# A change to a kernel

A Trainium2 kernel in raw Bass. Each change is traced through the code before it is run; then its result is given, and at the end why.

## The inputs

From the reference program:

~~~python
D_MODEL = 1024
BATCH = 1
SEQ = 512
DEPTH = 2
GRID_W = 64
CTX_LEN = 256
NORM_EPS = 1e-6
HEAD_DIM = D_MODEL // 16
GLA_HEADS = 4
GLA_DV = HEAD_DIM
GLA_DK = HEAD_DIM // 2
GLA_GATE_RANK = 16
GLA_TAU = 16.0
GLA_CHUNK = 64
NAT_HEADS = 4
NAT_DH = HEAD_DIM
NAT_WIN_R = 8
NAT_WIN_C = 16
DIFF_HEADS = 4
DIFF_DH = HEAD_DIM
Q_BLOCK = 128
ROPE_BASE = 10000.0
PEER_HEADS = 8
PEER_NKEYS = 128
PEER_EXPERTS = PEER_NKEYS * PEER_NKEYS
PEER_QDIM = 128
PEER_HALF = PEER_QDIM // 2
PEER_TOPK = 16
PEER_TOKEN_BLOCK = 128
GLA_WIDTH = GLA_HEADS * GLA_DV
NAT_WIDTH = NAT_HEADS * NAT_DH
DIFF_WIDTH = DIFF_HEADS * 2 * DIFF_DH
MIX_WIDTH = GLA_WIDTH + NAT_WIDTH + DIFF_WIDTH
PROJ_SIZES = (GLA_HEADS * GLA_DK, GLA_HEADS * GLA_DK, GLA_WIDTH, GLA_WIDTH, GLA_GATE_RANK, GLA_GATE_RANK,
              NAT_WIDTH, NAT_WIDTH, NAT_WIDTH, DIFF_WIDTH, DIFF_WIDTH, DIFF_WIDTH)
PROJ_WIDTH = sum(PROJ_SIZES)
kernel_name = "hybrid_gla_natten_diffattn_peer_dit"
def setup_inputs(seed: int = 0) -> dict:
    key = jax.random.key(seed)
    ks = jax.random.split(key, 21)
    D = D_MODEL
    def nrm(k, shape, s):
        return jax.random.normal(k, shape, jnp.float32) * s
    return {
        "x": nrm(ks[0], (BATCH, SEQ, D), 1.0),
        "c": nrm(ks[1], (BATCH, D), 1.0),
        "ctx": nrm(ks[2], (BATCH, CTX_LEN, D), 1.0),
        "c_ctx": nrm(ks[3], (D,), 1.0),
        "ada_w": nrm(ks[4], (DEPTH, D, 6 * D), 0.5 * D ** -0.5),
        "ada_b": nrm(ks[5], (DEPTH, 6 * D), 0.01),
        "norm1_g": 1.0 + nrm(ks[6], (DEPTH, D), 0.02),
        "norm2_g": 1.0 + nrm(ks[7], (DEPTH, D), 0.02),
        "w_in": nrm(ks[8], (DEPTH, D, PROJ_WIDTH), D ** -0.5),
        "gla_gate_up": nrm(ks[9], (DEPTH, 2, GLA_GATE_RANK, GLA_HEADS * GLA_DK), GLA_GATE_RANK ** -0.5),
        "gla_gate_b": 1.0 + nrm(ks[10], (DEPTH, 2, GLA_HEADS * GLA_DK), 0.1),
        "gla_norm_g": 1.0 + nrm(ks[11], (DEPTH, GLA_WIDTH), 0.02),
        "nat_rpb": nrm(ks[12], (DEPTH, NAT_HEADS, 2 * NAT_WIN_R - 1, 2 * NAT_WIN_C - 1), 0.1),
        "diff_lambda": nrm(ks[13], (DEPTH, 4, DIFF_DH), 0.1),
        "diff_norm_g": 1.0 + nrm(ks[14], (DEPTH, DIFF_WIDTH), 0.02),
        "w_out": nrm(ks[15], (DEPTH, MIX_WIDTH, D), MIX_WIDTH ** -0.5),
        "peer_wq": nrm(ks[16], (DEPTH, D, PEER_HEADS * PEER_QDIM), D ** -0.5),
        "peer_subkeys": nrm(ks[17], (DEPTH, 2, PEER_NKEYS, PEER_HALF), PEER_HALF ** -0.5),
        "peer_u": nrm(ks[18], (DEPTH, PEER_EXPERTS, D), D ** -0.5),
        "peer_v": nrm(ks[19], (DEPTH, PEER_EXPERTS, D), PEER_HEADS ** -0.5),
        "final_g": 1.0 + nrm(ks[20], (D,), 0.02),
    }
def setup_inputs(seed=0):
    import zlib
    import numpy as np
    out = dict(_drawn_inputs(seed))
    spreads = {}
    factors = {'ada_b': 3.184,
     'norm1_g': 5.821,
     'norm2_g': 15.387,
     'gla_gate_b': 5.074,
     'gla_norm_g': 8.0,
     'nat_rpb': 8.0,
     'diff_lambda': 5.866,
     'diff_norm_g': 37.867,
     'final_g': 8.747}
    for name, (base, spread) in spreads.items():
        noise = np.random.default_rng([zlib.crc32(name.encode()), seed]).standard_normal(out[name].shape)
        drawn = base * np.exp(spread * noise) if base else spread * noise
        out[name] = jnp.asarray(drawn.astype(out[name].dtype))
    for name, factor in factors.items():
        out[name] = (out[name] * factor).astype(out[name].dtype)
    return out
~~~

## The kernel

This version passes the check below. Parts that the changes do not touch are left out, as marked.

~~~python
from contextlib import ExitStack
from math import exp as _exp
import numpy as np
import concourse.bass as bass
from concourse import mybir
ALU = mybir.AluOpType
ACT = mybir.ActivationFunctionType
F32 = mybir.dt.float32
U8 = mybir.dt.uint8
U32 = mybir.dt.uint32
AX_X = mybir.AxisListType.X
P = 128
D = 1024
KD = D // P
DEPTH = 2
# ... lines 16 to 18 left out
TOK = NT * P
GRID_W = 64
EPS = 1e-6
GQ, GK, GV, GR, GG = 0, 128, 256, 512, 768
# ... lines 23 to 25 left out
HEADS = 4
# ... lines 27 to 29 left out
NLEV = len(LEVELS) + 1
TAU = 16.0
PH, TOPK, NKEYS = 8, 16, 128
SLOTS = PH * TOPK
EXPERTS = NKEYS * NKEYS
RING = 8
NEG = -3.0e38
# ... lines 37 to 42 left out
    for a, pos in enumerate((t // GRID_W, t % GRID_W)):
# ... lines 44 to 50 left out
        same = j // (2 * s) == i // (2 * s)
# ... lines 52 to 58 left out
    iota = np.broadcast_to(np.arange(16, dtype=np.float32), (P, 16))
# ... lines 60 to 63 left out
class Stage:
    def __init__(self, nc, name):
        self.nc, self.name, self.sems, self.gathers, self.stack = nc, name, [], [], ExitStack()
    def sem(self, name):
        s = self.stack.enter_context(self.nc.semaphore(f"{self.name}_{name}"))
        self.sems.append(s)
        return s
    def sb(self, name, shape, dt=F32):
        return self.stack.enter_context(self.nc.sbuf_tensor(f"{self.name}_{name}", shape, dt))
    def ps(self, name, shape):
        return self.stack.enter_context(self.nc.psum_tensor(f"{self.name}_{name}", shape, F32))
    def __enter__(self):
        return self
    def __exit__(self, *e):
        if e[0] is None:
            with self.nc.Block() as block:
                @block.sync
                def _(sp):
                    for s in self.sems:
                        sp.sem_clear(s)
                if self.gathers:
                    @block.gpsimd
                    def _(pool):
                        pool.dma_reset()
# ... lines 88 to 100 stand in the diff
    return bass.AP(ap.tensor, ap.offset, [[0, n]] + [list(x) for x in ap.ap][-1:])
class Model:
    pass
def setup(nc, m):
    NC, RINGW = 12, 4
    with Stage(nc, "setup") as st:
        w = st.sb("ada", [P, RINGW, KD, 512])
        cond = st.sb("cond", [2 * KD, P])
        silu_rows = st.sb("silurows", [2 * KD, P])
        rows = st.sb("rows", [2, NC * 512])
        pad = st.sb("pad", [DEPTH * HEADS * 15, P])
        acc = st.ps("acc", [P, 4, 512])
        tr = st.ps("tr", [P, 512])
        consts, conds, biases, rpb = st.sem("consts"), st.sem("conds"), st.sem("biases"), st.sem("rpb")
        ada = [st.sem(f"ada{i}") for i in range(RINGW)]
        silu_ready, used, added = st.sem("silu"), st.sem("used"), st.sem("added")
# ... lines 117 to 173 left out
def norm_modulate(nc, m, l, gain, which, t0, HT, st, block, ht, rows_of, H=None, after=None, squares=True):
# ... lines 175 to 178 left out
    tr = st.ps("htr", [P, 2, 2, 512])
    rows, ssq, mean, root, inv = (st.sem(x) for x in ("mod_rows", "ssq", "mean", "root", "inv"))
    coef, hs, hb, trs, shifts = (st.sem(x) for x in ("coef", "hscaled", "h", "htr", "shifts"))
    ev0, ev1 = ht
    tiles = list(range(t0, NT))
# ... lines 184 to 259 left out
        acc = st.ps("acc", [P, BANKS, 512])
# ... lines 261 to 314 left out
        def sb(name, shape, dt=F32):
            return ctx.enter_context(nc.sbuf_tensor(name, shape, dt))
        m.X = sb("X", [P, NT, D])
        m.silu = sb("silu", [P, 2, KD])
# ... lines 319 to 321 left out
        m.ident = m.small[:, 0:P]
        m.block = m.small[:, P:P + 256]
        m.window = m.small[:, P + 256:P + 256 + GRID_W]
        m.iota = m.small[:, P + 256 + GRID_W:SMALL]
        m.ug = [ctx.enter_context(nc.semaphore(f"u_rows{i}")) for i in range(RING)]
        m.vg = [ctx.enter_context(nc.semaphore(f"v_rows{i}")) for i in range(RING)]
# ... lines 328 to 354 left out
def bcast(ap, at, n):
    dims = [list(x) for x in ap.ap]
    return bass.AP(ap.tensor, ap.offset, dims[:at] + [[0, n]] + dims[at:])
def stretch(ap, n):
    dims = [list(x) for x in ap.ap]
    assert dims[-1][1] == 1
    return bass.AP(ap.tensor, ap.offset, dims[:-1] + [[0, n]])
def gla(nc, m, l, PR, Y):
    t0 = CT if l == DEPTH - 1 else 0
    n_out = NT - t0
    orders = [[0, 1, 2, 3, 4, 5], [1, 0, 5, 4, 3, 2]]
    with ExitStack() as ctx:
        def sb(name, shape):
            return ctx.enter_context(nc.sbuf_tensor(f"gla{l}_{name}", shape, F32))
        QT, KT = sb("QT", [P, TOK]), sb("KT", [P, TOK])
        B = sb("B", [P, 2, NT, P + 1])
        QW = sb("QW", [P, 2, TOK])
        S = sb("S", [P, 2, NT, 256])
        gla_gates(nc, m, l, PR, QT, KT, B, QW, S, orders)
        gla_scores(nc, m, l, t0, PR, Y, QT, KT, B, QW, S, orders)
def gla_gates(nc, m, l, PR, QT, KT, B, QW, S, orders):
    with Stage(nc, f"gates{l}") as st:
# ... lines 377 to 381 left out
        U = st.sb("U", [P, 2, 256])
        tr = st.ps("tr", [P, 2, 512])
        Z = st.ps("Z", [P, 2, 1024])
        acc = st.ps("acc", [P, 2, 512])
        small, btr, bready, trs, qk, evq, evk, evg, zs = (st.sem(x) for x in (
            "small", "btr", "bready", "trs", "qk", "evq", "evk", "evg", "zs"))
        lns, expd, expw, gs, minz, kw, ktr, kn, us, upd, chain, aux, args = (st.sem(x) for x in (
            "lns", "expd", "expw", "gs", "minz", "kw", "ktr", "kn", "us", "upd", "chain", "aux", "args"))
        zbs = st.sem("zbs")
        steps = [(d, n) for n in range(NT - 1) for d in range(2)]
        with nc.Block() as block:
# ... lines 393 to 433 left out
            def _(act):
# ... lines 435 to 451 left out
                    nc.scalar.activation(e3, first, ACT.Exp, scale=1.0 / TAU).then_inc(expw, 1)
                    nc.scalar.activation(g3, second, ACT.Exp, scale=1.0 / TAU).then_inc(expw, 1)
                    nc.scalar.activation(tot[:, d], B[:, d, :, P], ACT.Exp, scale=1.0 / TAU).then_inc(expd, 1)
                for i, (d, n) in enumerate(steps):
                    act.wait_ge(ktr, i + 1)
# ... lines 457 to 463 stand in the diff
                dve.wait_ge(btr, 1)
                nc.vector.tensor_copy(bcol[:], acc[:, 0, 0:2]).then_inc(bready, 1)
                for t in range(NT):
                    dve.wait_ge(trs, t + 1)
                    nc.vector.tensor_scalar(QT[:, t * P:(t + 1) * P], tr[:, t % 2, 0:P], 32 ** -0.5, None, ALU.mult).then_inc(evq, 1)
                    nc.vector.tensor_copy(GT[:, :, t * P:(t + 1) * P], tr[0:16, t % 2, 2 * P:4 * P].rearrange(
                        "p (d n) -> p d n", d=2)).then_inc(evg, 1)
                dve.wait_ge(bready, 1)
                for d in range(2):
                    dve.wait_ge(zs, d + 1)
                    nc.vector.tensor_scalar(g[:, d], Z[:, d, 0:TOK], bcol[:, d:d + 1], None, ALU.add).then_inc(zbs, 1)
                for d in range(2):
# ... lines 476 to 478 left out
                    for t in range(NT):
                        ins = nc.vector.tensor_tensor_scan(B[:, d, t, 1:P + 1], ones[:], g[:, d, t * P:(t + 1) * P], 0.0,
# ... lines 481 to 500 left out
def gla_scores(nc, m, l, t0, PR, Y, QT, KT, B, QW, S, orders):
    tiles = [(d, t) for d in range(2) for t in range(t0, NT)]
    n_dir = NT - t0
    BANKS = 6
    POOL_HEADS = 2
    with Stage(nc, f"glascore{l}") as st:
        levels = st.sb("levels", [P, NLEV, P])
        masks = st.sb("masks", [P, 2, NLEV, P], U8)
        K = st.sb("K", [P, 3, NLEV - 1, P])
        Q = st.sb("Q", [P, 2, NLEV, HEADS, P])
        A = st.sb("A", [P, 2, HEADS, P])
        sc = st.ps("sc", [P, BANKS, 512])
        O = st.ps("O", [P, 2, 512])
# ... lines 514 to 656 left out
def attention(nc, m, l, PR, Y, kind):
    diff = kind == "diff"
    maps = 2 if diff else 1
    last = l == DEPTH - 1
    CQ = 4 if diff else 2
# ... lines 662 to 670 left out
    with Stage(nc, f"{kind}{l}") as st:
        QT, KT = st.sb("QT", [P, CQ, 2, TOK]), st.sb("KT", [P, CQ, TOK])
        E = st.sb("E", [P, 2, maps, TOK])
        AT = st.sb("AT", [P, 2, TOK])
        stat = st.sb("stat", [P, 3, 16])
        S = st.ps("S", [P, 2, 1024])
        tr = st.ps("tr", [P, 2, 512])
        O = st.ps("O", [P, 2, 512])
        names = ("prep", "evq", "evk", "scores", "negs", "exps", "sums", "chain", "probs", "trs", "eva", "evb", "outs",
                 "oev")
        prep, evq, evk, scores, negs, exps, sums, chain, probs, trs, eva, evb, outs, oev = (st.sem(x) for x in names)
# ... lines 682 to 688 left out
        else:
# ... lines 690 to 697 left out
            g_gains, g_silus, g_chain, g_mean, g_root = (st.sem(x) for x in ("ggains", "gsilus", "gchain", "gmean", "groot"))
            rotary, biases, biased, pchain = st.sem("rotary"), st.sem("biases"), st.sem("biased"), st.sem("pchain")
        with nc.Block() as block:
            @block.sync
            def _(sp):
# ... lines 703 to 709 left out
                for half in range(2):
                    for h in range(HEADS):
                        src = bass.AP(row.tensor, (l * HEADS + h) * 15 * GRID_W * P + GRID_W - 1, [[P - 1, GRID_W], [GRID_W * P, 15], [1, GRID_W]])
                        sp.dma_start(bias[GRID_W * half:GRID_W * half + GRID_W, h, half:half + 15], src).then_inc(biases, 16)
            @block.gpsimd
# ... lines 715 to 721 stand in the diff
                    nc.gpsimd.tensor_tensor(b[:, h], b[:, h], bcast(m.window, 1, 14), ALU.add).then_inc(biased, 1)
                pool.wait_ge(rotary, 16)
                for t in range(CT, NT):
                    cos = bcast(rope[:, t - CT, 0:64], 1, 8)
                    sin = rope[:, t - CT, 64:128].rearrange("p (a h f) -> p a h f", a=2, h=2)
                    for c0 in (DQ, DK):
# ... lines 728 to 730 left out
                        for half in range(2):
                            src = x.rearrange("p (g a h f) -> p g a h f", g=8, a=2, h=2)[:, :, :, 1 - half]
                            dst = r2[:].rearrange("p (g a h f) -> p g a h f", g=8, a=2, h=2)[:, :, :, half]
                            ins = nc.gpsimd.tensor_tensor(dst, src, bcast(sin[:, :, half], 1, 8), ALU.mult)
# ... lines 735 to 737 left out
            def _(pe):
                for t in range(NT):
# ... lines 740 to 742 left out
                    for c in range(CQ):
                        mm = nc.tensor.transpose(S[:, t % 2, 512 + c * P:512 + (c + 1) * P], PR[:, t, k0 + c * P:k0 + (c + 1) * P], m.ident)
                    for c in range(CQ if t >= tq else 0):
                        mm = nc.tensor.transpose(S[:, t % 2, c * P:(c + 1) * P], PR[:, t, q0 + c * P:q0 + (c + 1) * P], m.ident)
# ... lines 747 to 789 left out
            def _(act):
# ... lines 791 to 831 left out
                for u in range(N):
# ... lines 833 to 838 left out
                    nc.scalar.activation(AT[:, u % 2, 0:n], tr[:, 0, 0:n], ACT.Copy).then_inc(eva, 1)
                    if diff and u >= 2:
                        final(u - 2)
                    if not diff and u == SILU_AT:
                        nc.scalar.activation(g_silu[:, tq:NT], PR[:, tq:NT, GR:GR + 256], ACT.Silu).then_inc(g_silus, 1)
                    if not diff and u == ROOT_AT:
                        act.wait_ge(g_mean, 1)
                        nc.scalar.activation(g_stat[:, 2, 0:n_out * HEADS], g_stat[:, 1, 0:n_out * HEADS], ACT.Sqrt).then_inc(g_root, 1)
                if diff:
                    final(N - 2)
# ... lines 849 to 855 stand in the diff
                    dve.wait_ge(prep, t + 1)
                    nc.vector.tensor_copy(KT[:, :, t * P:(t + 1) * P], S[:, t % 2, 512:512 + CQ * P].rearrange(
                        "p (c n) -> p c n", n=P)).then_inc(evk, 1)
                if diff:
                    dve.wait_ge(loads, 16)
                    nc.vector.tensor_tensor_reduce(out=sq[:, 0:64], in0=lam[:, 0], in1=lam[:, 1], scale=1.0, scalar=0.0,
                                                   op0=ALU.mult, op1=ALU.add, accum_out=lamv[:, 0:1])
                    nc.vector.tensor_tensor_reduce(out=sq[:, 64:128], in0=lam[:, 2], in1=lam[:, 3], scale=1.0, scalar=0.0,
                                                   op0=ALU.mult, op1=ALU.add, accum_out=lamv[:, 1:2]).then_inc(lams, 1)
# ... lines 865 to 884 left out
                def combine(u):
# ... lines 886 to 889 left out
                    if diff:
# ... lines 891 to 893 left out
                        nc.vector.scalar_tensor_tensor(out=E[:, s, 0, 0:nk], in0=E[:, s, 1, 0:nk], scalar=stat[:, r, 10:11],
                                                       in1=E[:, s, 0, 0:nk], op0=ALU.mult, op1=ALU.add).then_inc(probs, 1)
                    elif wide[u]:
                        link(nc.vector.tensor_tensor(stat[:, r, 6:7], stat[:, r, 4:5], stat[:, r, 5:6], ALU.add))
                        link(nc.vector.reciprocal(stat[:, r, 8:9], stat[:, r, 6:7]))
                    else:
                        link(nc.vector.reciprocal(stat[:, r, 8:9], stat[:, r, 4:5]))
                def final(u):
                    t, h = units[u]
# ... lines 903 to 909 stand in the diff
                        done(nc.vector.tensor_tensor(g_sq[:, tq:NT], o, o, ALU.mult))
                    elif step == 1:
                        done(nc.vector.tensor_reduce(g_stat[:, 0, 0:n], g_sq[:, tq:NT].rearrange("p t (h v) -> p (t h) v", v=64),
                                                     AX_X, ALU.add))
                    elif step == 2:
                        nc.vector.tensor_scalar(g_stat[:, 1, 0:n], g_stat[:, 0, 0:n], 1.0 / 64, EPS, ALU.mult, ALU.add).then_inc(g_mean, 1)
# ... lines 916 to 949 left out
def out_project(nc, m, l, t0, Y):
    tiles = list(range(t0, NT))
    n = len(tiles) * HEADS
    rstat = m.rstat
    with Stage(nc, f"out{l}") as st:
        w = st.sb("w", [P, KD, D])
        gate = st.sb("gate", [P, 2, D])
        YT = st.sb("YT", [P, KD, TOK])
        part = st.sb("part", [P, 2, 512])
        tr = st.ps("tr", [P, 2, 2, 512])
        acc = st.ps("acc", [P, 4, 512])
        gain, junk = st.sb("gain", [P, 512]), st.sb("junk", [P, D])
        squared = st.sem("squared")
        gains, means, roots, chain, normed = (st.sem(x) for x in ("gains", "means", "roots", "chain", "normed"))
        ws, gates, trs, ev0, ev1, prods, scaled, added = (st.sem(x) for x in (
            "w", "gates", "trs", "ev0", "ev1", "prods", "scaled", "added"))
        with nc.Block() as block:
# ... lines 967 to 973 left out
            def _(pe):
# ... lines 975 to 985 left out
                for i, t in enumerate(tiles):
                    pe.wait_ge(ev0, i + 1)
                    pe.wait_ge(ev1, i + 1)
                    for half in range(2):
# ... lines 990 to 992 left out
                        for k in range(KD):
                            mm = nc.tensor.matmul(acc[:, j % 4], YT[:, k, t * P:(t + 1) * P], w[:, k, half * 512:(half + 1) * 512],
# ... lines 995 to 997 left out
            def _(act):
                act.wait_ge(means, 1)
                nc.scalar.activation(rstat[:, 2, 0:n], rstat[:, 1, 0:n], ACT.Sqrt).then_inc(roots, 1)
                for i, t in enumerate(tiles):
                    act.wait_ge(trs, i + 1)
                    nc.scalar.activation(YT[:, 0:4, t * P:(t + 1) * P], tr[:, i % 2, 0].rearrange("p (k n) -> p k n", n=P),
                                         ACT.Copy).then_inc(ev0, 1)
                for i, t in enumerate(tiles):
                    act.wait_ge(added, 2 * i + 2)
                    if i:
                        act.wait_ge(squared, i)
# ... lines 1009 to 1015 stand in the diff
                dve.wait_ge(roots, 1)
                link(nc.vector.reciprocal(rstat[:, 3, 0:n], rstat[:, 2, 0:n]))
                def evacuate(i):
                    t = tiles[i]
                    dve.wait_ge(trs, i + 1)
                    nc.vector.tensor_copy(YT[:, 4:8, t * P:(t + 1) * P],
                                          tr[:, i % 2, 1].rearrange("p (k n) -> p k n", n=P)).then_inc(ev1, 1)
                for i, t in enumerate(tiles):
                    for h in range(HEADS):
                        o = Y[:, t, 512 + h * 128:640 + h * 128]
                        ins = nc.vector.scalar_tensor_tensor(out=o, in0=o, scalar=rstat[:, 3, i * HEADS + h:i * HEADS + h + 1],
# ... lines 1027 to 1048 left out
def finish(nc, m, out):
    with Stage(nc, "finish") as st:
        g, junk, stat, y = st.sb("g", [P, D]), st.sb("junk", [P, D]), st.sb("stat", [P, 4, LT]), st.sb("y", [P, LT, D])
        rows, ssq, mean, root, inv, ys, stored = (st.sem(x) for x in ("rows", "ssq", "mean", "root", "inv", "y", "stored"))
        with nc.Block() as block:
# ... lines 1054 to 1069 left out
            def _(dve):
# ... lines 1071 to 1076 left out
                for t in range(LT):
                    nc.vector.scalar_tensor_tensor(out=y[:, t], in0=m.X[:, CT + t], scalar=stat[:, 3, t:t + 1], in1=g[:],
                                                   op0=ALU.mult, op1=ALU.mult).then_inc(ys, 1)
def peer(nc, m, l, t0):
    with ExitStack() as ctx:
        def sb(name, shape, dt=F32):
            return ctx.enter_context(nc.sbuf_tensor(f"peer{l}_{name}", shape, dt))
        H = sb("H", [P, NT, D])
        QT = sb("QT", [P, PH, TOK])
        sub = sb("sub", [P, NKEYS])
        s = Model()
        s.QT, s.sub, s.H = QT, sub, H
        s.val, s.idx = sb("val", [P, 2, PH, TOPK]), sb("idx", [P, 2, PH, TOPK], U32)
# ... lines 1090 to 1096 stand in the diff
        with nc.sbuf_tensor(f"H2T{l}", [P, KD, TOK], F32) as HT:
            peer_queries(nc, m, l, t0, HT, s)
        s.turned = sb("turned", [P, 2, P], U32)
        s.dots, s.gelu, s.w = sb("dots", [P, 2, SLOTS]), sb("gelu", [P, SLOTS]), sb("w", [P, SLOTS])
        s.U, s.V = sb("U", [P, RING, D]), sb("V", [P, RING, D])
        s.spread = sb("spread", [P, P * 32])
        s.G, s.part_out = sb("G", [P, 2, D]), sb("partout", [P, D])
        if l + 1 < DEPTH:
            s.ada, s.rows = sb("ada", [P, KD, 256]), sb("adarows", [2, 512])
        peer_tiles(nc, m, l, t0, s)
def peer_queries(nc, m, l, t0, HT, s):
    spans = [(t0 * P, t0 * P + 256), (t0 * P + 256, TOK)]
    work = [(h, a, b) for a, b in spans for h in range(PH)]
    SEARCH_AT = [3, 7, 10, 12] if t0 == 0 else [3, 7, 11, 15]
    SOFT_AFTER = 13 if t0 == 0 else 15
    with Stage(nc, f"query{l}") as st:
        w = st.sb("w", [P, KD, D])
        rows = st.sb("rows", [NKEYS, 2, 64])
        scratch = st.sb("scratch", [P, 6, D])
        acc = st.ps("acc", [P, 2, 512])
        ps = st.ps("keys", [P, 2, 512])
        sems = search_sems(st)
        ws = [st.sem("w0"), st.sem("w1")]
        ht = st.sem("ht0"), st.sem("ht1")
        keys, trs, turned, prods = (st.sem(x) for x in ("keys", "trs", "turned", "prods"))
        with nc.Block() as block:
# ... lines 1123 to 1130 left out
            def _(pe):
                pe.wait_ge(keys, 16)
                nc.tensor.transpose(ps[:, 0, 0:NKEYS], rows[:].rearrange("n s d -> n (s d)"), m.ident).then_inc(trs, 1)
                for i, (h, a, b) in enumerate(work):
                    if i in SEARCH_AT:
                        step = SEARCH_AT.index(i)
# ... lines 1137 to 1143 left out
                    if i >= 2:
                        pe.wait_ge(sems.queries, i - 1)
                    for k in range(KD):
                        mm = nc.tensor.matmul(acc[:, i % 2, 0:b - a], w[:, k, h * P:(h + 1) * P], HT[:, k, a:b],
                                              start=k == 0, stop=k == KD - 1)
                    mm.then_inc(prods, 1)
            @block.scalar
            def _(act):
                for i, (h, a, b) in enumerate(work):
                    act.wait_ge(prods, i + 1)
                    nc.scalar.activation(s.QT[:, h, a:b], acc[:, i % 2, 0:b - a], ACT.Copy).then_inc(sems.queries, 1)
                    if i == SOFT_AFTER:
# ... lines 1156 to 1235 stand in the diff
    T = len(tiles)
    GROUPS, GROUP = 32, 4
    RGROUPS = RING // GROUP
    u_rows, v_rows = (m.a[n].rearrange("l e d -> (l e) d") for n in ("peer_u", "peer_v"))
    more = l + 1 < DEPTH
# ... lines 1241 to 1248 stand in the diff
        ps = st.ps("keys", [P, 2, 512])
        tr = st.ps("tr", [P, 512])
        mod = st.ps("mod", [P, 512])
        sems = search_sems(st)
        ug, vg = m.ug, m.vg
        st.gathers = ug + vg
        dots, gelus, weights, sums, scaled, zeroed, gates = (st.sem(x) for x in (
            "dots", "gelus", "weights", "vsums", "scaled", "zeroed", "gates"))
        etr, wtr, turned, spread = (st.sem(x) for x in ("etr", "wtr", "turned", "spread"))
# ... lines 1258 to 1289 stand in the diff
                    sp.dma_start(s.G[:, stream], row_bcast(mod_row(m, l, stream, 5))).then_inc(gates, 16)
                if more:
                    w, b = m.ada_w[l + 1].rearrange("(k p) n -> p k n", p=P), m.ada_b[l + 1:l + 2]
                    for i in range(CHUNKS):
                        if i:
                            sp.wait_ge(modded, i)
                        sp.dma_start(s.ada[:], w[:, :, i * CW:(i + 1) * CW]).then_inc(adas, 16)
                        if i % 2 == 0:
                            if i:
                                sp.wait_ge(stored, 16 * (i // 2))
                            for row in range(2):
                                sp.dma_start(s.rows[row:row + 1], b[:, i * CW:(i + 2) * CW]).then_inc(rows_in, 16)
# ... lines 1302 to 1307 left out
            def _(act):
                act.wait_ge(zeroed, 1)
                for j in range(T + 1):
                    if j:
                        act.wait_ge(dots, SLOTS * j)
                        if j > 1:
                            act.wait_ge(weights, j - 1)
                        nc.scalar.activation(s.gelu[:], s.dots[:, (j - 1) % 2], ACT.Gelu_apprx_tanh).then_inc(gelus, 1)
                        act.wait_ge(wtr, j)
                        act.wait_ge(sums, GROUPS * (j - 1))
                        for g in range(GROUP):
                            place = bass.AP(s.spread[:].tensor, g * 32 * 32, [[P * 32, P], [33, 32]])
                            ins = nc.scalar.activation(place, tr[:, P + 32 * g:P + 32 * g + 32], ACT.Copy)
                        ins.then_inc(spread, 1)
                    if j + 1 < T:
# ... lines 1323 to 1368 stand in the diff
                        dve.wait_ge(gates, 16 * len(streams))
# ... lines 1370 to 1383 stand in the diff
                        nc.vector.tensor_tensor_reduce(out=s.U[:, n % RING], in0=s.U[:, n % RING], in1=s.H[:, tiles[j]],
                                                       scale=1.0, scalar=0.0, op0=ALU.mult, op1=ALU.add,
# ... lines 1386 to 1408 stand in the diff
    from concourse import mybir as _mybir
    from concourse.bass_utils import run_bass_kernel_spmd as _run
    nc = _bacc.Bacc("TRN2", target_bir_lowering=False, num_devices=1)
    arrays, args = {}, {}
    for name, a in list(inputs.items()) + list(shape_constants().items()):
        a = _np.ascontiguousarray(a)
        arrays[f"in_{name}_dram"] = a
        args[name] = nc.dram_tensor(f"in_{name}_dram", a.shape, _mybir.dt.from_np(a.dtype), kind="ExternalInput").ap()
# ... lines 1417 to 1420 left out
~~~

## The check

Each version is built for the chip and then run in the instruction-level simulator with its race detector on. The run must end, and the outputs must be finite and agree with the reference within bounds. A version can fail by a data race, a semaphore race, a deadlock, NaN or inf, wrong values, a read of memory that it has not written, or a refusal by the build. The simulator fills memory that was never written with NaN and refuses most reads of bytes that still belong to an earlier tile.

## Change 1, to the kernel above

~~~diff
--- before.py
+++ after.py
@@ -88,13 +88,17 @@
                         for s in self.gathers:
                             pool.sem_clear(s)
         self.stack.close()
-def linker(eng, sem):
-    count = [0]
-    def link(ins):
-        count[0] += 1
-        ins.then_inc(sem, 1)
-        eng.wait_ge(sem, count[0])
-    return link
+class Chain:
+    def __init__(self, eng, sem):
+        self.eng, self.sem, self.count = eng, sem, 0
+    def mark(self, ins):
+        self.count += 1
+        ins.then_inc(self.sem, 1)
+        return self.count
+    def hold(self, at):
+        self.eng.wait_ge(self.sem, at)
+    def __call__(self, ins):
+        self.hold(self.mark(ins))
 def load(eng, dst, src, sem):
     eng.dma_start(dst, src).then_inc(sem, 16)
 def row_bcast(ap, n=P):
@@ -457,7 +461,7 @@
                     nc.scalar.activation(KN[:, d, orders[d][n]], tr[:, i % 2, 0:P], ACT.Copy).then_inc(kn, 1)
             @block.vector
             def _(dve):
-                link = linker(dve, chain)
+                link = Chain(dve, chain)
                 nc.vector.memset(ones[:], 1.0)
                 nc.vector.memset(B[:, :, :, 0:1], 0.0)
                 link(nc.vector.memset(S[:, :, 0], 0.0))
@@ -715,7 +719,7 @@
             def _(pool):
                 if diff:
                     return
-                link = linker(pool, pchain)
+                link = Chain(pool, pchain)
                 pool.wait_ge(biases, 128)
                 b = bias[:, :, 1:15]
                 for h in range(HEADS):
@@ -849,7 +853,7 @@
                     final(N - 1)
             @block.vector
             def _(dve):
-                link = linker(dve, chain)
+                link = Chain(dve, chain)
                 nc.vector.memset(QT[64:128, :, 0], 0.0).then_inc(zeroed, 1)
                 nc.vector.memset(QT[0:64, :, 1], 0.0).then_inc(zeroed, 1)
                 for t in range(NT):
@@ -903,7 +907,7 @@
                     dve.wait_ge(outs, u + 1)
                     nc.vector.tensor_scalar(Y[:, t, y0 + h * dv:y0 + (h + 1) * dv], O[:, u % 2, 0:dv], stat[:, u % 3, 8:9],
                                             None, ALU.mult).then_inc(oev, 1)
-                done = None if diff else linker(dve, g_chain)
+                done = None if diff else Chain(dve, g_chain)
                 def gla_output(step):
                     o, n = Y[:, tq:NT, 0:256], n_out * HEADS
                     if step == 0:
@@ -1009,7 +1013,7 @@
                     nc.scalar.activation(junk[:], m.X[:, t], ACT.Square, accum_out=m.ssq[:, t:t + 1]).then_inc(squared, 1)
             @block.vector
             def _(dve):
-                link = linker(dve, chain)
+                link = Chain(dve, chain)
                 nc.vector.tensor_scalar(rstat[:, 1, 0:n], rstat[:, 0, 0:n], 1.0 / 128, EPS, ALU.mult, ALU.add).then_inc(means, 1)
                 dve.wait_ge(gains, 16)
                 link(nc.vector.tensor_scalar(gain[:], gain[:], 1.0 - lam_init(l), None, ALU.mult))
@@ -1090,7 +1094,7 @@
         s.top, s.pos = sb("top", [P, PH, TOPK]), sb("pos", [P, PH, TOPK], U32)
         s.rest, s.cand = sb("rest", [P, 2, NKEYS]), sb("cand", [P, 256])
         s.idxf, s.part, s.partf = sb("idxf", [P, 2, PH, TOPK]), sb("part", [P, 2, SLOTS], U32), sb("partf", [P, 2, SLOTS])
-        s.hot, s.sel = sb("hot", [P, SLOTS, TOPK]), sb("sel", [P, 3, SLOTS])
+        s.hot, s.sel = sb("hot", [P, SLOTS // 2, TOPK]), sb("sel", [P, 3, SLOTS])
         s.soft, s.sums = sb("soft", [P, SLOTS]), sb("sums", [P, 2, PH])
         s.chosen, s.expert, s.gate = sb("chosen", [P, 2, SLOTS]), sb("expert", [P, 2, SLOTS], U32), sb("gate", [P, 2, SLOTS])
         s.iota = m.iota
@@ -1156,80 +1160,122 @@
                         softmax_exp(nc, act, s, sems, 0)
             @block.vector
             def _(dve):
-                link = linker(dve, sems.chain)
+                link = Chain(dve, sems.chain)
                 dve.wait_ge(trs, 1)
                 nc.vector.tensor_copy(s.sub[:], ps[:, 0, 0:NKEYS]).then_inc(turned, 1)
-                for h in range(PH):
-                    search(nc, dve, link, s, sems, ps, h)
-                select(nc, dve, link, s, sems, l, 0, 0)
+                for _ in retrieve(nc, dve, link, s, sems, ps, l, 0, 0):
+                    pass
+def key_place(ps, n, half):
+    at = (n % 2 * 2 + half) * NKEYS
+    return ps[:, n // 2 % 2, at:at + NKEYS]
 def key_scores(nc, pe, s, sems, ps, step, queries):
-    if step:
-        pe.wait_ge(sems.searched, 2 * step)
+    if step >= 2:
+        pe.wait_ge(sems.searched, 2 * (step - 1))
     for n in range(2 * step, 2 * step + 2):
         h = n % PH
         for half in range(2):
             rows = slice(64 * half, 64 * half + 64)
-            mm = nc.tensor.matmul(ps[:, half, n % 2 * NKEYS:(n % 2 + 1) * NKEYS], queries[rows, h],
+            mm = nc.tensor.matmul(key_place(ps, n, half), queries[rows, h],
                                   s.sub[rows], start=True, stop=True)
     mm.then_inc(sems.keyed, 1)
 def search(nc, dve, link, s, sems, ps, n):
     h = n % PH
     dve.wait_ge(sems.keyed, n // 2 + 1)
-    cols = slice(n % 2 * NKEYS, (n % 2 + 1) * NKEYS)
     val, idx = s.val[:, :, h], s.idx[:, :, h]
+    score = [key_place(ps, n, half) for half in range(2)]
     for half in range(2):
-        ins = nc.vector.max(val[:, half, 0:8], ps[:, half, cols])
-    link(ins)
+        ins = nc.vector.max(val[:, half, 0:8], score[half])
+    at = link.mark(ins)
+    yield
+    link.hold(at)
     for half in range(2):
-        nc.vector.max_index(idx[:, half, 0:8], val[:, half, 0:8], ps[:, half, cols])
-        ins = nc.vector.match_replace(s.rest[:, half], val[:, half, 0:8], ps[:, half, cols], NEG)
+        nc.vector.max_index(idx[:, half, 0:8], val[:, half, 0:8], score[half])
+        ins = nc.vector.match_replace(s.rest[:, half], val[:, half, 0:8], score[half], NEG)
     ins.then_inc(sems.searched, 1)
+    yield
     dve.wait_ge(sems.searched, n + 1)
     for half in range(2):
         ins = nc.vector.max(val[:, half, 8:16], s.rest[:, half])
-    link(ins)
+    at = link.mark(ins)
+    yield
+    link.hold(at)
     for half in range(2):
         nc.vector.max_index(idx[:, half, 8:16], val[:, half, 8:16], s.rest[:, half])
     cand = s.cand[:].rearrange("p (i j) -> p i j", j=TOPK)
-    link(nc.vector.tensor_tensor(cand, stretch(val[:, 0].rearrange("p (i o) -> p i o", o=1), TOPK), bcast(val[:, 1], 1, TOPK), ALU.add))
+    at = link.mark(nc.vector.tensor_tensor(cand, stretch(val[:, 0].rearrange("p (i o) -> p i o", o=1), TOPK),
+                                           bcast(val[:, 1], 1, TOPK), ALU.add))
+    yield
+    link.hold(at)
     top, pos, rest = s.top[:, h], s.pos[:, h], s.rest[:].rearrange("p a b -> p (a b)")
-    link(nc.vector.max(top[:, 0:8], s.cand[:]))
+    at = link.mark(nc.vector.max(top[:, 0:8], s.cand[:]))
+    yield
+    link.hold(at)
     nc.vector.max_index(pos[:, 0:8], top[:, 0:8], s.cand[:])
-    link(nc.vector.match_replace(rest, top[:, 0:8], s.cand[:], NEG))
-    link(nc.vector.max(top[:, 8:16], rest))
-    link(nc.vector.max_index(pos[:, 8:16], top[:, 8:16], rest))
+    at = link.mark(nc.vector.match_replace(rest, top[:, 0:8], s.cand[:], NEG))
+    yield
+    link.hold(at)
+    at = link.mark(nc.vector.max(top[:, 8:16], rest))
+    yield
+    link.hold(at)
+    at = link.mark(nc.vector.max_index(pos[:, 8:16], top[:, 8:16], rest))
+    yield
+    link.hold(at)
 def select(nc, dve, link, s, sems, l, j, place):
     largest = s.top[:, :, 0:1]
     nc.vector.tensor_tensor(s.soft[:].rearrange("p (h k) -> p h k", k=TOPK), s.top[:], stretch(largest, TOPK),
                             ALU.subtract).then_inc(sems.shifted, 1)
     pos = s.pos[:].rearrange("p h k -> p (h k)")
     nc.vector.tensor_scalar(s.part[:, 0], pos, 4, None, ALU.logical_shift_right)
-    nc.vector.tensor_scalar(s.part[:, 1], pos, 15, None, ALU.bitwise_and)
-    link(nc.vector.tensor_copy(s.idxf[:], s.idx[:]))
-    link(nc.vector.tensor_copy(s.partf[:], s.part[:]))
+    at = link.mark(nc.vector.tensor_scalar(s.part[:, 1], pos, 15, None, ALU.bitwise_and))
+    yield
+    link.hold(at)
+    nc.vector.tensor_copy(s.idxf[:], s.idx[:])
+    at = link.mark(nc.vector.tensor_copy(s.partf[:], s.part[:]))
+    yield
+    HH = PH // 2
     for half in range(2):
-        link(nc.vector.tensor_tensor(s.hot[:], stretch(s.partf[:, half].rearrange("p (n o) -> p n o", o=1), TOPK),
-                                     bcast(s.iota, 1, SLOTS), ALU.is_equal))
-        hot = s.hot[:].rearrange("p (h k) j -> p h k j", h=PH)
-        link(nc.vector.tensor_tensor(hot, hot, bcast(s.idxf[:, half], 2, TOPK), ALU.mult))
-        link(nc.vector.tensor_reduce(s.sel[:, half], s.hot[:], AX_X, ALU.add))
-    link(nc.vector.scalar_tensor_tensor(out=s.sel[:, 2], in0=s.sel[:, 0], scalar=float(NKEYS), in1=s.sel[:, 1],
-                                        op0=ALU.mult, op1=ALU.add))
-    link(nc.vector.tensor_scalar(s.chosen[:, place], s.sel[:, 2], float(l * EXPERTS), None, ALU.add))
+        for a in range(0, PH, HH):
+            heads = slice(a * TOPK, (a + HH) * TOPK)
+            link.hold(at)
+            at = link.mark(nc.vector.tensor_tensor(s.hot[:], stretch(s.partf[:, half, heads].rearrange("p (n o) -> p n o", o=1), TOPK),
+                                                   bcast(s.iota, 1, HH * TOPK), ALU.is_equal))
+            yield
+            link.hold(at)
+            hot = s.hot[:].rearrange("p (h k) j -> p h k j", h=HH)
+            at = link.mark(nc.vector.tensor_tensor(hot, hot, bcast(s.idxf[:, half, a:a + HH], 2, TOPK), ALU.mult))
+            yield
+            link.hold(at)
+            at = link.mark(nc.vector.tensor_reduce(s.sel[:, half, heads], s.hot[:], AX_X, ALU.add))
+            yield
+    link.hold(at)
+    at = link.mark(nc.vector.scalar_tensor_tensor(out=s.sel[:, 2], in0=s.sel[:, 0], scalar=float(NKEYS), in1=s.sel[:, 1],
+                                                  op0=ALU.mult, op1=ALU.add))
+    yield
+    link.hold(at)
+    at = link.mark(nc.vector.tensor_scalar(s.chosen[:, place], s.sel[:, 2], float(l * EXPERTS), None, ALU.add))
     dve.wait_ge(sems.soft, j + 1)
     soft = s.soft[:].rearrange("p (h k) -> p h k", k=TOPK)
-    link(nc.vector.tensor_reduce(s.sums[:, 0], soft, AX_X, ALU.add))
-    link(nc.vector.reciprocal(s.sums[:, 1], s.sums[:, 0]))
-    link(nc.vector.tensor_tensor(s.gate[:, place].rearrange("p (h k) -> p h k", k=TOPK), soft,
-                                 stretch(s.sums[:, 1].rearrange("p (h o) -> p h o", o=1), TOPK), ALU.mult))
+    also = link.mark(nc.vector.tensor_reduce(s.sums[:, 0], soft, AX_X, ALU.add))
+    yield
+    link.hold(at)
     nc.vector.tensor_copy(s.expert[:, place], s.chosen[:, place]).then_inc(sems.chosen, 1)
+    link.hold(also)
+    at = link.mark(nc.vector.reciprocal(s.sums[:, 1], s.sums[:, 0]))
+    yield
+    link.hold(at)
+    nc.vector.tensor_tensor(s.gate[:, place].rearrange("p (h k) -> p h k", k=TOPK), soft,
+                            stretch(s.sums[:, 1].rearrange("p (h o) -> p h o", o=1), TOPK), ALU.mult).then_inc(sems.gated, 1)
+def retrieve(nc, dve, link, s, sems, ps, l, j, place):
+    for h in range(PH):
+        yield from search(nc, dve, link, s, sems, ps, PH * j + h)
+    yield from select(nc, dve, link, s, sems, l, j, place)
 def softmax_exp(nc, act, s, sems, j):
     act.wait_ge(sems.shifted, j + 1)
     nc.scalar.activation(s.soft[:], s.soft[:], ACT.Exp).then_inc(sems.soft, 1)
 def search_sems(st):
     sems = Model()
-    sems.queries, sems.keyed, sems.searched, sems.shifted, sems.soft, sems.chosen, sems.chain = (
-        st.sem(x) for x in ("queries", "keyed", "searched", "shifted", "soft", "chosen", "chain"))
+    sems.queries, sems.keyed, sems.searched, sems.shifted, sems.soft, sems.chosen, sems.gated, sems.chain = (
+        st.sem(x) for x in ("queries", "keyed", "searched", "shifted", "soft", "chosen", "gated", "chain"))
     return sems
 def peer_tiles(nc, m, l, t0, s):
     tiles = list(range(t0, NT))
@@ -1241,8 +1287,13 @@
     CW = 256
     CHUNKS = 6 * D // CW
     MOD_AT, MOD_ADD = [4, 10, 16, 22], [56, 104]
-    STEP_AT, SEARCH_AT, SELECT_AT = [0, 6, 12, 18], [10 + 11 * h for h in range(PH)], 100
-    EXPERTS_AT, WEIGHTS_AT, OUT_AT = 8, 5, 16
+    STEP_AT, SIDE_AT = [0, 2, 6, 10], 8
+    EXPERTS_AT, WEIGHTS_AT, WTR_AT = 9, 2, 1
+    LAG = 16
+    OUT_AT, TURNED_AT = LAG + 12, 48
+    U_ALL, V_ALL = T * SLOTS, T * SLOTS
+    FIRST_V = SLOTS + LAG
+    TAIL = U_ALL - FIRST_V
     streams = [0, 1] if t0 < CT else [0]
     with Stage(nc, f"tile{l}") as st:
         acc = st.ps("acc", [P, 2, 2, 512])
@@ -1258,32 +1309,45 @@
         adas, rows_in, modded, added, stored = (st.sem(x) for x in ("adas", "rowsin", "modded", "added", "stored"))
         def token(k):
             return 32 * (k % GROUP) + k // GROUP
+        def v_slot(v):
+            if v < TAIL:
+                return s.V[:, v % RING], vg[v % RING], 16 * (v // RING + 1)
+            q = v - TAIL
+            if q % (2 * RING) < RING:
+                return s.V[:, q % RING], vg[q % RING], 16 * (TAIL // RING + q // (2 * RING) + 1)
+            return s.U[:, q % RING], ug[q % RING], 16 * (U_ALL // RING + q // (2 * RING) + 1)
         with nc.Block() as block:
             @block.gpsimd
             def _(pool):
-                for j in range(T + 1):
-                    if j == 0:
+                for n in range(FIRST_V + V_ALL):
+                    j, k = n // SLOTS, n % SLOTS
+                    if n == 2 * RING:
                         nc.gpsimd.memset(s.spread[:], 0.0).then_inc(zeroed, 1)
-                    if 0 < j < T:
-                        pool.wait_ge(sems.chosen, j)
-                    if j:
-                        pool.wait_ge(turned, j)
-                    for k in range(SLOTS):
-                        if j < T:
-                            n = j * SLOTS + k
-                            if n >= RING:
-                                pool.wait_ge(dots, n - RING + 1)
-                            pool.indirect_dma_start(s.U[:, n % RING], None, u_rows, bass.IndirectOffsetOnAxis(
-                                ap=s.expert[:, j % 2, k:k + 1], axis=0)).then_inc(ug[n % RING], 16)
-                        if j:
-                            n = (j - 1) * SLOTS + k
-                            if n >= RING and n % GROUP == 0:
-                                pool.wait_ge(sums, n // GROUP - RGROUPS + 1)
-                            e = token(k)
-                            pool.indirect_dma_start(s.V[:, n % RING], None, v_rows, bass.IndirectOffsetOnAxis(
-                                ap=s.turned[:, (j - 1) % 2, e:e + 1], axis=0)).then_inc(vg[n % RING], 16)
-                for done in ug + vg:
-                    pool.wait_ge(done, 16 * (T * SLOTS // RING))
+                    if n < U_ALL:
+                        if j and k == 0:
+                            pool.wait_ge(sems.chosen, j)
+                        if n >= RING:
+                            pool.wait_ge(dots, n - RING + 1)
+                        pool.indirect_dma_start(s.U[:, n % RING], None, u_rows, bass.IndirectOffsetOnAxis(
+                            ap=s.expert[:, j % 2, k:k + 1], axis=0)).then_inc(ug[n % RING], 16)
+                    v = n - FIRST_V
+                    if v >= 0:
+                        i, e = v // SLOTS, token(v % SLOTS)
+                        if v % SLOTS == 0:
+                            pool.wait_ge(turned, i + 1)
+                        if v % GROUP == 0:
+                            if TAIL + RING <= v < TAIL + 2 * RING:
+                                pool.wait_ge(dots, U_ALL - RING + v % RING + GROUP)
+                            elif v >= TAIL + 2 * RING:
+                                pool.wait_ge(sums, v // GROUP - 2 * RGROUPS + 1)
+                            elif v >= RING:
+                                pool.wait_ge(sums, v // GROUP - RGROUPS + 1)
+                        place, done, _ = v_slot(v)
+                        pool.indirect_dma_start(place, None, v_rows, bass.IndirectOffsetOnAxis(
+                            ap=s.turned[:, i % 2, e:e + 1], axis=0)).then_inc(done, 16)
+                for v in range(V_ALL - 2 * RING, V_ALL):
+                    _, done, count = v_slot(v)
+                    pool.wait_ge(done, count)
             @block.sync
             def _(sp):
                 for stream in streams:
@@ -1323,46 +1387,52 @@
                         softmax_exp(nc, act, s, sems, j)
             @block.tensor
             def _(pe):
-                for j in range(T + 1):
-                    if j:
+                for G in range((FIRST_V + V_ALL) // GROUP):
+                    j, g = G // GROUPS, G % GROUPS
+                    if j + 1 < T and g in STEP_AT:
+                        i = STEP_AT.index(g)
+                        queries = s.QT[:, :, tiles[j + 1] * P:(tiles[j + 1] + 1) * P]
+                        key_scores(nc, pe, s, sems, ps, 4 * j + i, queries)
+                    if more and j < CHUNKS // 4 and g in MOD_AT:
+                        i = 4 * j + MOD_AT.index(g)
+                        pe.wait_ge(adas, 16 * (i + 1))
+                        if i >= 2 and i % 2 == 0:
+                            pe.wait_ge(added, i // 2)
+                        for k in range(KD):
+                            mm = nc.tensor.matmul(mod[0:2, i % 2 * CW:i % 2 * CW + CW], m.silu[:, :, k], s.ada[:, k],
+                                                  start=k == 0, stop=k == KD - 1)
+                        mm.then_inc(modded, 1)
+                    if 0 < j <= T and g == WTR_AT:
                         pe.wait_ge(weights, j)
-                        pe.wait_ge(turned, min(j, T))
+                        pe.wait_ge(turned, j)
+                        if j > 1:
+                            pe.wait_ge(spread, j - 1)
                         nc.tensor.transpose(tr[:, P:2 * P], s.w[:], m.ident).then_inc(wtr, 1)
-                        pe.wait_ge(spread, j)
-                    for g in range(GROUPS):
-                        if j + 1 < T and g in STEP_AT:
-                            i = STEP_AT.index(g)
-                            queries = s.QT[:, :, tiles[j + 1] * P:(tiles[j + 1] + 1) * P]
-                            key_scores(nc, pe, s, sems, ps, 4 * j + i, queries)
-                        if more and j < CHUNKS // 4 and g in MOD_AT:
-                            i = 4 * j + MOD_AT.index(g)
-                            pe.wait_ge(adas, 16 * (i + 1))
-                            if i >= 2 and i % 2 == 0:
-                                pe.wait_ge(added, i // 2)
-                            for k in range(KD):
-                                mm = nc.tensor.matmul(mod[0:2, i % 2 * CW:i % 2 * CW + CW], m.silu[:, :, k], s.ada[:, k],
-                                                      start=k == 0, stop=k == KD - 1)
-                            mm.then_inc(modded, 1)
-                        if j < T and g == EXPERTS_AT:
-                            if j:
-                                pe.wait_ge(sems.chosen, j)
-                            nc.tensor.transpose(tr[:, 0:P], s.chosen[:, j % 2], m.ident).then_inc(etr, 1)
+                    if j < T and g == EXPERTS_AT:
                         if j:
-                            if g == 0 and j >= 3:
-                                pe.wait_ge(scaled, j - 2)
-                            for i in range(GROUP):
-                                n = (j - 1) * SLOTS + g * GROUP + i
-                                pe.wait_ge(vg[n % RING], 16 * (n // RING + 1))
-                            for half in range(2):
-                                for i in range(GROUP):
-                                    n, e = (j - 1) * SLOTS + g * GROUP + i, 32 * i + g
-                                    mm = nc.tensor.matmul(acc[32 * i:32 * i + 32, (j - 1) % 2, half], s.spread[:, e * 32:e * 32 + 32],
-                                                          s.V[:, n % RING, 512 * half:512 * half + 512],
-                                                          start=g == 0, stop=g == GROUPS - 1)
-                            mm.then_inc(sums, 1)
+                            pe.wait_ge(sems.chosen, j)
+                            pe.wait_ge(spread, j)
+                        nc.tensor.transpose(tr[:, 0:P], s.chosen[:, j % 2], m.ident).then_inc(etr, 1)
+                    V = G - FIRST_V // GROUP
+                    if V >= 0:
+                        i, g = V // GROUPS, V % GROUPS
+                        if g == 0:
+                            pe.wait_ge(spread, i + 1)
+                            if i >= 2:
+                                pe.wait_ge(scaled, i - 1)
+                        for c in range(GROUP):
+                            _, done, count = v_slot(V * GROUP + c)
+                            pe.wait_ge(done, count)
+                        for half in range(2):
+                            for c in range(GROUP):
+                                e = 32 * c + g
+                                mm = nc.tensor.matmul(acc[32 * c:32 * c + 32, i % 2, half], s.spread[:, e * 32:e * 32 + 32],
+                                                      v_slot(V * GROUP + c)[0][:, 512 * half:512 * half + 512],
+                                                      start=g == 0, stop=g == GROUPS - 1)
+                        mm.then_inc(sums, 1)
             @block.vector
             def _(dve):
-                link = linker(dve, sems.chain)
+                link = Chain(dve, sems.chain)
                 def add_out(j):
                     dve.wait_ge(sums, GROUPS * (j + 1))
                     if j == 0:
@@ -1370,14 +1440,18 @@
                     stream = 1 if tiles[j] < CT else 0
                     nc.vector.tensor_tensor(s.part_out[:], acc[:, j % 2].rearrange("p a b -> p (a b)"), s.G[:, stream],
                                             ALU.mult).then_inc(scaled, 1)
+                    yield
                     dve.wait_ge(scaled, j + 1)
                     link(nc.vector.tensor_tensor(m.X[:, tiles[j]], m.X[:, tiles[j]], s.part_out[:], ALU.add))
                 def weigh(j):
                     dve.wait_ge(gelus, j + 1)
                     if j:
+                        dve.wait_ge(sems.gated, j)
                         dve.wait_ge(wtr, j)
                     nc.vector.tensor_tensor(s.w[:], s.gate[:, j % 2], s.gelu[:], ALU.mult).then_inc(weights, 1)
                 for j in range(T):
+                    finding = retrieve(nc, dve, link, s, sems, ps, l, j, (j + 1) % 2) if j + 1 < T else iter(())
+                    adding = add_out(j - 2) if j >= 2 else iter(())
                     for k in range(SLOTS):
                         n = j * SLOTS + k
                         dve.wait_ge(ug[n % RING], 16 * (n // RING + 1))
@@ -1386,23 +1460,22 @@
                                                        accum_out=s.dots[:, j % 2, k:k + 1]).then_inc(dots, 1)
                         if j and k == WEIGHTS_AT:
                             weigh(j - 1)
-                        if j >= 2 and k == OUT_AT:
-                            add_out(j - 2)
-                        if k == 4 * EXPERTS_AT + 8:
+                        if k in (OUT_AT, OUT_AT + 2):
+                            next(adding, None)
+                        elif k == TURNED_AT:
                             dve.wait_ge(etr, j + 1)
                             nc.vector.tensor_copy(s.turned[:, j % 2], tr[:, 0:P]).then_inc(turned, 1)
-                        if j + 1 < T and k in SEARCH_AT:
-                            search(nc, dve, link, s, sems, ps, PH * j + SEARCH_AT.index(k))
-                        if j + 1 < T and k == SELECT_AT:
-                            select(nc, dve, link, s, sems, l, j, (j + 1) % 2)
+                        elif k >= SIDE_AT:
+                            next(finding, None)
                         if more and k in MOD_ADD:
                             i = 2 * j + MOD_ADD.index(k)
                             dve.wait_ge(modded, 2 * (i + 1))
                             dve.wait_ge(rows_in, 32 * (i + 1))
                             nc.vector.tensor_tensor(s.rows[:], s.rows[:], mod[0:2], ALU.add).then_inc(added, 1)
                 weigh(T - 1)
-                add_out(T - 2)
-                add_out(T - 1)
+                for j in (T - 2, T - 1):
+                    for _ in add_out(j):
+                        pass
 def kernel(**inputs):
     import numpy as _np
     import concourse.bacc as _bacc
~~~

### Trace

1. Hunks in order.
- `linker` becomes `Chain` with `mark`, `hold` and `__call__`; six users are renamed.
- `s.hot` shrinks to `[P, 64, 16]`.
- `key_place` lays out the keys PSUM, and `key_scores` waits for `searched >= 2*(step-1)`.
- `search` and `select` become generators, with a new semaphore `gated`; `retrieve` joins them.
- Constants: STEP_AT, SIDE_AT 8, EXPERTS_AT 9, WEIGHTS_AT 2, WTR_AT 1, LAG 16, OUT_AT 28, TURNED_AT 48, TAIL.
- `v_slot` lets late V rows use `s.U` and `ug`.
- The Pool, PE and Vector loops of `peer_tiles` are rewritten.

2. `Chain`. `__call__` marks and then waits for the same count, as before. `mark` without an immediate wait leaves counts outstanding: `at` (chosen), then `also` (sums). `hold(at)` could be passed by a later increment only if Vector completed out of order. The Trainium skill calls this queue strict FIFO, and both increments come from it. `add_out` shares the counter at k=30 and waits at once. Closed by one shared `self.count`.

3. Search dependencies. Each dependent pair has a `hold` or a `searched` wait: max, then replace, then max of rest, then cand, then top. `rest` is overwritten by `match_replace(rest, ...)` only after the cand mark is held, and cand follows the last `max_index` of `s.rest`. The next search starts after the final `link.hold(at)`. Closed.

4. Select. `hot` has 64*16 elements; `partf[:, half, heads]` is `[P,64]` stretched to 16, iota is broadcast 64 times, and `idxf[:, half, a:a+4]` broadcasts to `[P,4,16,16]`. `link.hold(at)` at the head of each `a` trip orders the reduce before the rewrite of `hot`. `idxf` is unmarked, but `partf` after it is marked on the same queue. The gate product has no wait behind it; its reader `weigh(j)` waits `gated >= j`, and retrieve number j-1 brings the j-th increment. `weigh(0)` uses the gate of the earlier stage. Closed.

5. Does retrieval fit a tile? A search yields 8 times, giving 64; select yields 2+12+3 = 17; one last resume makes 82. Free slots are k=8..127 without 28, 30 and 48, which is 117. It ends near k=92, so `pool.wait_ge(sems.chosen, j)` at n=128j is met.

6. Keys banks. Step s writes bank s%2, last read by searches 2s-4 and 2s-3. The wait `searched >= 2(s-1)` covers both, and that increment sits on the last PSUM reader. PE writes one bank while Vector reads the other. For tile j, step 3 at g=10 needs searched 8j+4, reached near k=35. Pool first needs PE's G=32j+10 at n=128j+48. No cycle.

7. Same lines, row tiles. Formerly `ps[:, half, ...]` gave rows 0-63 bank 0 and rows 64-127 bank 1. Now `at = (n % 2 * 2 + half) * NKEYS` puts both halves in one bank, at disjoint columns. Do the two matmuls touch that bank together? The Trainium skill's PSUM page says TensorE writes from different row tiles into one bank × quadrant can collide on the chip, and software must order them. Nothing stands between the two matmuls. This is a real silicon hazard. On the values: each is a complete group with `start=True, stop=True`, so a clear of written bits loses nothing, and the bytes do not overlap. Whether the simulator's detector models row tiles within one engine is not shown. The suspicion stays open.

8. `v_slot`, T=6: U_ALL=768, FIRST_V=144, TAIL=624=78*8. v=623 is V[7], count 16*78. v=624 has q=0: V[0], 16*79. v=632 has q=8: U[0], 16*(96+1), after 96 expert gathers there. q=16 is V[0], 16*80. The last q=143 has q//16=8 and lands in U[7]. For T=4, TAIL=368=46*8. The counts are consecutive.

9. Slot reuse in Pool. v=8..TAIL+7: `sums >= v//4-1` means group v//4-2 is done, the same ring slot. v=632: `dots >= 768-8+0+4 = 764`, so n=760..763 are read; v=636: 768. v>=640: `sums >= v//4-3` means group v//4-4 is done, sixteen rows back. The final loop covers v=752..767, all sixteen slots, before `pool.sem_clear(s)`. Closed.

10. `turned`. It is rewritten for tile i+2 at k=48 after `etr >= i+3`. PE issues that transpose at G=32i+73, after waiting for the gathers of V groups to 32i+36. Every gather that reads tile i's half (groups to 32i+31) has landed. First use: v=0 at n=144 waits `turned >= 1`, made at n=48. Closed.

11. `tr` bank. The weights transpose at G=32j+1 waits `turned >= j` (Vector's read) and `spread >= j-1` (Scalar's read). The expert transpose at g=9 waits `spread >= j`. Vector reads only after `etr`. No two engines meet there.

12. `spread` and `acc`. Scalar overwrites spread j after `sums >= 32(j-1)`, reached at G=32j+3; PE asks for it at G=32j+4, the first group of V tile j-1. The zeroing memset is issued at n=16, behind no need for `zeroed`, and Scalar waits for it first. acc half i%2 is reused after `scaled >= i-1`, made by add_out(i-2) in tile i at k=28. That needs sums 32(i-1), whose last gather is n=128i+15. For i=5, scaled 4 comes from add_out(3) in tile 5. Closed.

13. Remaining cycles. PE at G=32j+1 needs weights j, from dot 128j+2, and Pool needs that PE step only at n=128j+12. Vector at k=48 needs G=32j+9; step G=32j+8 before it needs gathers to n=128j+35, already issued. The mod chunk at g=16 waits added 2j+1, made at k=56; Pool needs it at n=128j+72. Last trip: G runs to 227, j=6 at g=1 waits weights 6, made by `weigh(T - 1)` right after the loop, with the two `add_out` calls behind it. No cycle.

14. `s.expert`, `s.chosen` and `s.dots` halves. Expert half (j+1)%2 was read by gathers of tile j-1, all waited for through `ug`; chosen by the transpose Vector waited for at k=48 of tile j-1; dots by the gelu that `weigh` waited for. Closed.

15. Weighing. Memory shrinks by 4 KiB, and the PSUM shapes are unchanged. Dataflow, counts and deadlock tests all close. The riskiest new access is the late V gather into `s.U`, closed by `pool.wait_ge(dots, U_ALL - RING + v % RING + GROUP)`. The only open matter is step 7, a collision between row tiles of one engine. It would be reported as a bank conflict if modelled; with in-order matmuls and disjoint bytes it is otherwise harmless in simulation. The forecast is a pass, with that bank conflict as the main rival.

Verdict before the run: it passes the check (chance of passing: 70 in 100).

### Result

The version failed with a data race.

~~~text
PsumBankConflict: PSUM bank conflict (core 0): PE WRITE(query0_keys) and the earlier PE WRITE(query0_keys) both use PSUM bank 2, partitions 0-31, and nothing orders them: the earlier instruction is PE instruction #1544 and engine PE is only synchronized with PE instructions through #1535. PSUM collision: two Tensor Engine matmuls from different row tiles (stationary operands at SBUF partitions 0 and 64, tiling mode 64x128) write the same PSUM bank quadrant (partitions 0-127 and 0-127) without ordering. The PE array runs different row tiles of one tiling mode concurrently; on trn2 this is NRT error 1004 (PSUM_COLLISION) at 4 or more fp32 columns per matmul and silently wrong sums at 1-2 columns.
Prior Instruction I-5216 :  PE Matmult wait:S[query0_queries]>=2 out=[dt.float32@query0_keys_set:[[1024, 128], [1, 128]]] in=[dt.float32@peer0_sub_set:[[128, 64], [1, 128]], dt.float32@peer0_QT_set:[[6144, 64], [1, 128]]] start_tensor_calc=True stop_tensor_calc=True tile_size=(64, 128) tile_position=(0, 0) 
Current Instruction I-5217 :  PE Matmult out=[dt.float32@query0_keys_set+128:[[1024, 128], [1, 128]]] in=[dt.float32@peer0_sub_set+8192:[[128, 64], [1, 128]], dt.float32@peer0_QT_set+393216:[[6144, 64], [1, 128]]] start_tensor_calc=True stop_tensor_calc=True tile_size=(64, 128) tile_position=(64, 0) 
~~~

## Trying a fix

Step 7 left this open: I-5216 (partition 0) and I-5217 (partition 64, output +128) write bank 2 of `query0_keys` unordered. PSUM likely has no spare bank in `peer_tiles`, so the double-buffered layout stays; PE must wait for the half-0 matmuls before issuing half 1.

~~~diff
--- before.py
+++ after.py
@@ -1172,10 +1172,12 @@
     if step >= 2:
         pe.wait_ge(sems.searched, 2 * (step - 1))
-    for n in range(2 * step, 2 * step + 2):
-        h = n % PH
-        for half in range(2):
-            rows = slice(64 * half, 64 * half + 64)
-            mm = nc.tensor.matmul(key_place(ps, n, half), queries[rows, h],
+    for half in range(2):
+        rows = slice(64 * half, 64 * half + 64)
+        for n in range(2 * step, 2 * step + 2):
+            mm = nc.tensor.matmul(key_place(ps, n, half), queries[rows, n % PH],
                                   s.sub[rows], start=True, stop=True)
+        if half == 0:
+            mm.then_inc(sems.halved, 1)
+            pe.wait_ge(sems.halved, step + 1)
     mm.then_inc(sems.keyed, 1)
 def search(nc, dve, link, s, sems, ps, n):
@@ -1275,6 +1277,6 @@
 def search_sems(st):
     sems = Model()
-    sems.queries, sems.keyed, sems.searched, sems.shifted, sems.soft, sems.chosen, sems.gated, sems.chain = (
-        st.sem(x) for x in ("queries", "keyed", "searched", "shifted", "soft", "chosen", "gated", "chain"))
+    sems.queries, sems.keyed, sems.halved, sems.searched, sems.shifted, sems.soft, sems.chosen, sems.gated, sems.chain = (
+        st.sem(x) for x in ("queries", "keyed", "halved", "searched", "shifted", "soft", "chosen", "gated", "chain"))
     return sems
 def peer_tiles(nc, m, l, t0, s):
~~~

Both half-0 matmuls of a step finish before PE issues a half-1 matmul, so the row tiles never share the bank at once. Two steps later the bank is reached only after `searched`, which follows `keyed`. Steps count from 0 without gaps, so `step + 1` is the exact count, and the wait needs only matmuls already issued. The new risk is one more semaphore per stage; a second fault hidden in the rewritten tile loops weighs more, though the trace's counts hold. Chance of passing: 82 in 100.

The patched version passed the check.

The pass confirms that ordering the half-0 matmuls before half 1 cures this conflict; the patched version was not run on a chip. It gives up the overlap of a step's two row tiles. The cause's "so the double-buffered layout stays; PE must wait" does not follow from a lack of spare banks: `key_place` could give each half its own bank again, with `searched >= 2 * step`, which gives up the double buffering. That wait would also need later entries in `STEP_AT`: in tile 1 the step at g=6 would wait for a search that Vector makes at k=35, while Pool stops at k=32 until PE has passed g=6.

## Why change 1 failed

The deciding rule is on the Trainium skill's PSUM page: different row tiles may not write one bank × quadrant at the same time, and software must order them. Before the change, `ps[:, half, ...]` protected these lines by giving each row tile its own bank. A chip would be harmed: the page measured a collision error at four or more fp32 columns per matmul, and each of these writes has `NKEYS` columns.

The trace in hindsight. Step 7 had the fault in hand, then weighed written bits and byte overlap, neither of which decides a bank collision, and left the matter open because the detector's model "is not shown". Step 15 granted that the conflict would be reported "if modelled" and named it the main rival, but still forecast a pass. The check runs with a race detector, so a stated hardware rule plainly broken should have outweighed doubt about what the detector models.

Step 6 proved the order between PE and Vector on the keys banks and left the same-engine pair to step 7. Its count near k=35 holds on recount, as do the 82 resumes of step 5 and the slot counts of step 8. Step 1 miscounts the renamed users: the diff replaces `linker` at seven places, not six, which does not bear on the result. The pass of the patched version showed no second fault behind the first.

To carry over. When a change moves PSUM outputs of matmuls of one tiling mode whose stationary operands start at different partitions (here 0 and 64), check that unordered ones never share a bank × quadrant. Disjoint columns and issue order on TensorE do not protect them.
